# A change to a kernel

A Trainium2 kernel in raw Bass. Each change is traced through the code before it is run; then its result is given, and at the end why.

## The inputs

From the reference program:

~~~python
D_MODEL = 1024
BATCH = 1
SEQ = 512
DEPTH = 1
D_MIX = D_MODEL
D_A = D_MIX // 2
D_B = D_MIX - D_A
CHUNK = 128
H_A = 4
HD_A = D_A // H_A
H_B = 4
HD_B = D_B // H_B
CONV_W = 31
D_FF = 4 * D_MODEL
IN_COLS = 2 * D_A + 2 * D_B
EPS = 1e-6
HEAD_DIM = 64
DSA_HEADS = 8
DIFF_HEADS = 4
DIFF_DIM = 64
IDX_HEADS = 8
IDX_DIM = 64
TOPK_MAX = 256
D_FF_2 = 4 * D_MODEL
ROPE_THETA = 10000.0
Q_BLOCK = 128
NEG = -1e30
DSA_W = DSA_HEADS * HEAD_DIM
DIFF_W = DIFF_HEADS * 2 * DIFF_DIM
MIX_W = DSA_W + DIFF_W
IN_SIZES = (DSA_W, DSA_W, DSA_W,
            IDX_HEADS * IDX_DIM, IDX_DIM, IDX_HEADS,
            DIFF_W, DIFF_W, DIFF_W)
IN_COLS_2 = int(sum(IN_SIZES))
SPLIT_POINTS = tuple(int(v) for v in np.cumsum(IN_SIZES)[:-1])
f32 = jnp.float32
_drawn_inputs = setup_inputs
def setup_inputs(seed=0):
    out = dict(first_inputs(seed))
    for name, value in second_inputs(seed + 1).items():
        if name != "x":
            out[name + "_2"] = value
    return out
def setup_inputs(seed=0):
    import zlib
    import numpy as np
    out = dict(_drawn_inputs(seed))
    spreads = {}
    factors = {'sgu_ln_g': 9.54,
     'sgu_ln_b': 23.607,
     'conv_ln_b': 3.391,
     'g_post_mix_2': 3.989,
     'g_pre_mlp_2': 12.617,
     'g_post_mlp_2': 45.136,
     'g_diff_sub_2': 12.129,
     'lambda_q1_2': 43.528,
     'lambda_k1_2': 200.0,
     'lambda_q2_2': 2.781,
     'sgu_b': 3.059}
    for name, (base, spread) in spreads.items():
        noise = np.random.default_rng([zlib.crc32(name.encode()), seed]).standard_normal(out[name].shape)
        drawn = base * np.exp(spread * noise) if base else spread * noise
        out[name] = __import__('jax').numpy.asarray(drawn.astype(out[name].dtype))
    for name, factor in factors.items():
        out[name] = (out[name] * factor).astype(out[name].dtype)
    return out
~~~

## The kernel

This version passes the check below. Parts that the changes do not touch are left out, as marked.

~~~python
from contextlib import ExitStack
import math
import numpy as np
import concourse.bass as bass
from concourse import mybir
F32 = mybir.dt.float32
F32R = mybir.dt.float32r
ALU = mybir.AluOpType
ACT = mybir.ActivationFunctionType
P = 128
D = 1024
S = 512
KT = D // P
TB = S // P
FF = 4 * D
FT = FF // P
FH = FT // 2
TAPS = 31
PAD = TAPS - 1
POOL_TAPS = 10
HEADS = 8
HD = 64
# ... lines 23 to 25 left out
NEG = -1e30
TAKEN = -3e38
LAM_INIT = 0.8 - 0.6 * math.exp(0.0)
IDX_SCALE = (8 ** -0.5) * (64 ** -0.5)
# ... lines 30 to 35 stand in the diff
C_OUT1 = C_U + 4
C_FF1 = C_OUT1 + 8
C_IDXK = C_FF1 + 4 * FH
C_QI = C_IDXK + 1
# ... lines 40 to 43 left out
C_QK = C_VA + 4
C_OUT2 = C_QK + 8
C_FF2 = C_OUT2 + 8
CHUNKS = C_FF2 + 4 * FH
E_V, E_U, E_OUT1 = 8, 12, 16
E_FF1 = E_OUT1 + 16
E_P2 = E_FF1 + 2 * FH
# ... lines 51 to 56 left out
DIFF_TILES = DIFF_HEADS * TB
PAIRS = HEADS // 2
TILES = DIFF_TILES + PAIRS * TB
SPREAD_AT = {14: 0, 15: 1, 19: 2, 20: 3}
HIGH_AT = {16: 0, 17: 1, 19: 2, 20: 3}
# ... lines 62 to 67 stand in the diff
QK_EVICTED = (0, 0, 0, 1, 2, 3, 4, 6)
MOVES_AFTER = {C_QK + 10: 6, C_QK + 12: 7, C_QK + 13: 8, C_QK + 15: 9}
def part_at(n):
    if n < 10:
# ... lines 72 to 75 left out
def pieces_at(n):
    if n < min(PIECES):
        return range(0)
    first = sum(PIECES.get(m, 3) for m in range(min(PIECES), n))
    return range(first, first + PIECES.get(n, 3))
# ... lines 81 to 87 left out
def score_columns(n):
    tb = n % TB
    return slice(P, 3 * P) if tb == 1 else slice(0, (tb + 1) * P)
# ... lines 91 to 96 left out
for _name, _n in (("norm1", 8), ("norm2", 8), ("final", 8), ("pre_mix", 8), ("post_mix", 8),
                  ("pre_mlp", 8), ("conv_b", 4), ("conv_g", 4), ("conv_lb", 4),
                  ("diff_g", 1), ("sgu_g", 4), ("sgu_lb", 4), ("conv_w", 4 * TAPS)):
    COLS[_name] = _at
    _at += _n
# ... lines 102 to 107 stand in the diff
        place = [nc.sbuf_base + (-nc.sbuf_base) % 64]
        def size(shape):
            return 4 * int(np.prod(shape[1:]))
        def at(name, shape, dt, offset):
            return nc.alloc_sbuf_tensor_at(name, shape, dt, offset=offset)
        def sb(name, shape, dt=F32):
            offset = place[0]
            place[0] += size(shape) + (-size(shape)) % 32
            return at(name, shape, dt, offset)
        def sem(name):
            return ctx.enter_context(nc.semaphore(name))
        x = sb("x", [P, KT, S])
        xh_at = place[0]
        xh = sb("xh", [P, KT, S], F32R)
        xl_at = place[0]
# ... lines 123 to 128 stand in the diff
        ul_at = place[0]
        ul = sb("ul", [P, FH, S], F32R)
        ident = sb("ident", [P, P])
        ones = sb("ones", [P, P])
# ... lines 133 to 137 left out
        rb = sb("rb", [P, S])
        ss = sb("ss", [P, S])
        sq = [sb(f"sq{i}", [P, S]) for i in range(2)]
        sd = sb("sd", [P, 8])
        totals = sb("totals", [P, TB])
        row_squares = sb("row_squares", [P, 8])
        row_bias = sb("row_bias", [P, TB])
        row_factor = sb("row_factor", [P, 8])
# ... lines 146 to 152 stand in the diff
        mvs = sb("mvs", [P, TB, 8])
        stats = sb("stats", [P, TB, 8])
        max8 = sb("max8", [P, 3, 8])
        wnat = sb("wnat", [P, TB, 32])
# ... lines 157 to 160 left out
        nlam = sb("nlam", [P, 8])
        behind = place[0]
        half = FH // 2 * S * 4
        ug = at("ug", [P, 4, S], F32, uh_at + half)
# ... lines 165 to 170 left out
        rows = at("rows", [P, NROWS], F32, behind)
        mix_shift = at("mix_shift", [P, 4, P], F32, behind + 4 * NROWS)
        gpad = at("gpad", [P, 4, PAD + S], F32, behind + 7296)
        qi = at("qi", [P, 4, S], F32, uh_at)
        ka = at("ka", [P, 4, S], F32, uh_at)
        qd = at("qd", [P, 4, S], F32, uh_at + 8192)
        kd = at("kd", [P, 4, S], F32, uh_at + 16384)
        qa = at("qa", [P, 4, S], F32, uh_at + 24576)
        va = at("va", [P, TB, 512], F32, ul_at)
        vd = at("vd", [P, TB, 512], F32, ul_at + 8192)
        ropey = at("ropey", [P, 2, 2, S], F32, ul_at + 16384)
        probs4 = at("probs4", [P, 4, S], F32, ul_at + 24576)
        ym = at("ym", [P, KT, S], F32, uh_at + 8192)
        y0 = at("y0", [P, TB, 512], F32, behind)
        post = at("post", [P, D], F32, behind + 8192)
# ... lines 186 to 191 stand in the diff
        sinr = at("sinr", [P, S], F32, behind + 12288)
        probs5 = at("probs5", [P, S], F32, behind + 8192)
        probs6 = at("probs6", [P, S], F32, behind + 14336)
        probs = [probs4[:, i] for i in range(4)] + [probs5[:], probs6[:]]
        pT = [[tmp[3], vd[:, 0]], [tmb[2], vd[:, 1]]]
        turn_bank = [3, 0]
        relus = [sq[0], sq[1], tmb[2], tmp[3]]
        kept = [tmb[0], tmb[1], rb, vd[:, 2]]
        assert behind + 16384 <= nc.sbuf_usable_end, (behind + 16384, nc.sbuf_usable_end)
        bank = [ctx.enter_context(nc.psum_tensor(f"bank{i}", [P, S], F32)) for i in range(8)]
# ... lines 202 to 211 left out
        raw_loaded = [sem(f"raw_loaded{i}") for i in range(SLOTS)]
        high_ready, split_ready, chunk_done = sem("high_ready"), sem("split_ready"), sem("chunk_done")
# ... lines 214 to 216 left out
        sums_done, totals_ready, sd_ready, rn_ready, bc_done, bc_used = (
            sem("sums_done"), sem("totals_ready"), sem("sd_ready"), sem("rn_ready"), sem("bc_done"), sem("bc_used"))
        xh_ready, xl_ready, sq_ready, sq_added = sem("xh_ready"), sem("xl_ready"), sem("sq_ready"), sem("sq_added")
        xg_ready, x1_ready, part_done, conv_pool = sem("xg_ready"), sem("x1_ready"), sem("part_done"), sem("conv_pool")
        x1_kept, tap_ready, first_even_done = sem("x1_kept"), sem("tap_ready"), sem("first_even_done")
        evacuated, down_out = sem("evacuated"), sem("down_out")
        dve_chain = sem("dve_chain")
        sig_ready, glu_ready, conv_step = sem("sig_ready"), sem("glu_ready"), sem("conv_step")
        centered, cm_ready, head_sq, silu_ready = (
            sem("centered"), sem("cm_ready"), sem("head_sq"), sem("silu_ready"))
        u_ready, v_stats, v_std, v_factor, v_normed = (
            sem("u_ready"), sem("v_stats"), sem("v_std"), sem("v_factor"), sem("v_normed"))
        mix_sums, mix_shifts, mixed, mix_shifted, mix_used = (
            sem("mix_sums"), sem("mix_shifts"), sem("mixed"), sem("mix_shifted"), sem("mix_used"))
# ... lines 231 to 236 stand in the diff
        tables_scaled, rope_step, rope_ready = sem("tables_scaled"), sem("rope_step"), sem("rope_ready")
        rope_moved = [sem("rope_moved_even"), sem("rope_moved_odd")]
        ki_ready, ki_moved, wi_transposed, wnat_ready = (
            sem("ki_ready"), sem("ki_moved"), sem("wi_transposed"), sem("wnat_ready"))
        logit_done, relu_out, score_step, top_step = (
            sem("logit_done"), sem("relu_out"), sem("score_step"), sem("top_step"))
        scores_done, shifted, exp_done, probs_ready, turned, pT_ready, pv_done, o_kept = (
            sem("scores_done"), sem("shifted"), sem("exp_done"), sem("probs_ready"), sem("turned"),
            sem("pT_ready"), sem("pv_done"), sem("o_kept"))
        lam_exp, eps_scaled = sem("lam_exp"), sem("eps_scaled")
        ym_gained, y_scaled, x4_ready, x4_kept = (
            sem("ym_gained"), sem("y_scaled"), sem("x4_ready"), sem("x4_kept"))
        post_loaded, x4_turned, x4_moved, rows_done = (
            sem("post_loaded"), sem("x4_turned"), sem("x4_moved"), sem("rows_done"))
        first_squares, first_bias, first_gained, last_squares, last_root, last_factor, last_gained, first_scaled = (
# ... lines 252 to 257 stand in the diff
        @block.sync
        def _(sp):
            stream = a["wstream"]
            for k in range(KT):
                if k == 0:
                    sp.dma_start(raw[0][:, 0:512], stream[0][:, 0:512]).then_inc(half_loaded, 16)
                sp.dma_start(x[:, k], a["xT"][k]).then_inc(x_loaded[k], 16)
                if k == 3:
                    sp.dma_start(raw[0][:, 512:], stream[0][:, 512:]).then_inc(raw_loaded[0], 16)
                if k == 4:
                    sp.dma_start(raw[1][:], stream[1]).then_inc(raw_loaded[1], 16)
            for c in (2, 3):
                sp.dma_start(raw[c][:], stream[c]).then_inc(raw_loaded[c], 16)
            def load_rounds(first, last):
                with sp.Fori(first, last) as i:
                    for c in range(SLOTS):
                        sp.wait_ge(split_ready, i * SLOTS + (c - SLOTS + 1))
                        sp.dma_start(raw[c][:], stream[bass.ds(i * SLOTS + c, 1), :, :].rearrange("a p n -> (a p) n")
                                     ).then_inc(raw_loaded[c], 16)
            def load(n):
                sp.wait_ge(split_ready, n - SLOTS + 1)
                sp.dma_start(raw[n % SLOTS][:], stream[n]).then_inc(raw_loaded[n % SLOTS], 16)
            def move_rope(g, dst, m):
                sp.wait_ge(rope_ready, g + 1)
                if g == 7:
                    sp.wait_ge(logit_done, 24)
                for hh in range(4):
                    for part in range(2):
                        p0 = 64 * (hh % 2) + 32 * part
# ... lines 287 to 293 stand in the diff
                    g = MOVES_AFTER[n]
                    move_rope(g, (qa, ka)[g % 2], (g - 6) // 2)
            load_rounds(moving + 3, CHUNKS // SLOTS)
            for n in range(CHUNKS // SLOTS * SLOTS, CHUNKS):
                load(n)
            def store(t, d):
                ds = slice(512 * d, 512 * d + 512)
                sp.dma_start(a["out"][t][:, ds], x4rows[:, t, ds]).then_inc(stored, 16)
            for t in range(TB):
                sp.wait_ge(result, t + 1)
                store(t, 1)
                if t:
                    sp.wait_ge(pool_result, t)
# ... lines 307 to 311 left out
        def _(pool):
# ... lines 313 to 327 left out
            def high(c):
                nc.gpsimd.tensor_scalar(wh[c][:], raw[c][:], 1.0, 1.0, ALU.mult, ALU.mult).then_inc(high_ready, 1)
            def low(c):
                nc.gpsimd.tensor_tensor(wl[c][:], raw[c][:], wh[c][:].bitcast(F32), ALU.subtract
                                        ).then_inc(split_ready, 1)
# ... lines 333 to 354 left out
            def split_rounds(first, last):
                with pool.Fori(first, last) as i:
                    for c in range(SLOTS):
                        pool.wait_ge(raw_loaded[c], i * 16 + 16)
                        pool.wait_ge(chunk_done, i * SLOTS + (c - SLOTS + 1))
                        pool.sem_inc(slot_open, 1)
                        high(c)
                        pool.wait_ge(high_ready, i * SLOTS + (c + 1))
                        low(c)
# ... lines 364 to 382 left out
            def conv_taps(n):
                for t in range(pool_taps[0], pool_taps[0] + n):
                    src, w = gpad[:, 3, t:t + S], col("conv_w", 3 * TAPS + t)
# ... lines 386 to 396 left out
            def x4_squares():
# ... lines 398 to 400 left out
                for k in range(2, KT):
                    pool.wait_ge(sq_ready, done + k + 1)
                    pool.wait_ge(sq_added, done + k)
                    nc.gpsimd.tensor_tensor(ss[:], ss[:], sq[k % 2][:], ALU.add).then_inc(sq_added, 1)
# ... lines 405 to 408 left out
                           C_OUT1 + 3: (lambda: head_low(1), ),
                           C_OUT1 + 4: (lambda: conv_taps(POOL_TAPS - 8),),
                           C_OUT1 + 6: (lambda: head_low(2),)}
            for n in range(SLOTS, C_FF1):
# ... lines 413 to 420 stand in the diff
                    head_low2(0)
                    head_low2(1)
            split_rounds(last_round + 1, (C_FF2 + 3) // SLOTS)
            second_round = (C_FF2 + 3) // SLOTS
# ... lines 425 to 428 left out
            split_rounds(second_round + 1, CHUNKS // SLOTS)
# ... lines 430 to 436 left out
        def _(pe):
            mm = nc.tensor.matmul
            def three(out, wh_, wl_, mh, ml, start, stop):
                mm(out, wh_, mh, start=start, stop=False)
                mm(out, wh_, ml, start=False, stop=False)
                return mm(out, wl_, mh, start=False, stop=stop)
            def chunk_transposed(s, out, mh, ml, operand=None, tiles0=0, start=True, stop=True, hooks={},
                                 tokens=slice(0, S)):
                for k in range(8):
                    if operand is not None:
                        pe.wait_ge(operand[0], operand[1] + k + 1)
                    ks = slice(k * P, k * P + P)
                    last = three(out, wh[s][:, ks], wl[s][:, ks], mh[:, tiles0 + k, tokens], ml[:, tiles0 + k, tokens],
                                 start and k == 0, stop and k == 7)
                    if k in hooks:
                        hooks[k]()
                last.then_inc(chunk_done, 1)
# ... lines 454 to 473 left out
            def several(n0, banks, tiles0, between=None, evacuated_before=None, lag=0):
                for turn in range(8 + lag * (len(banks) - 1)):
                    for c, b in enumerate(banks):
# ... lines 477 to 480 left out
                        ks = slice(k * P, k * P + P)
# ... lines 482 to 516 left out
            def head_sums(h):
                at = 4 * (h % 2)
# ... lines 519 to 666 left out
            def feed_first(c0, e0, xl0, i, squares, together, between=None):
                several(c0, range(together), xl0, between, evacuated_before=e0 - 4)
                sums_at, spread_at = (0, 2) if i == 5 else (2, 4)
                norms = {sums_at: lambda: norm_sums(i, ss, 0, sq_added, squares),
                         spread_at: lambda: norm_spread(i)}
                for c in range(together, 4):
                    pe.wait_ge(split_ready, c0 + c + 1)
                    pe.wait_ge(evacuated, e0 + c - 3)
# ... lines 675 to 688 stand in the diff
                        pe.wait_ge(split_ready, dn0 + c + 1)
                        if kk == 0 and h:
                            pe.wait_ge(down_out, 8 * h + o - 1)
                        chunk_transposed((dn0 + c) % SLOTS, bank[4 + o][:], uh, ul, tiles0=8 * kk,
                                         operand=(ul_ready, ul0 + h * FH + 8 * kk) if o == 0 else None,
                                         start=kk == 0, stop=kk == 1)
                    with pe.Fori(1, 4) as r:
                        for c in range(4):
                            o, kk = divmod(c, 2)
                            pe.wait_ge(split_ready, r * 4 + (dn0 + c + 1))
                            if kk == 0:
                                pe.wait_ge(down_out, r * 2 + (8 * h + o - 1))
# ... lines 701 to 828 left out
            def project_part(c, k0, k1):
                out, slot = bank[QK_BANKS[c]], (C_QK + c) % SLOTS
# ... lines 831 to 833 left out
                for k in range(k0, k1):
                    ks = slice(k * P, k * P + P)
# ... lines 836 to 910 left out
            for h in range(2):
                up0 = C_FF2 + 2 * FH * h
# ... lines 913 to 924 left out
        def _(act):
# ... lines 926 to 1030 left out
            for k in range(KT):
                act.wait_ge(x1_ready, k + 1)
                A(xh[:, k], x1_bank[k % 4][:], ACT.Copy, scale=col("norm2", k)).then_inc(xh_ready, 1)
                A(x[:, k], x1_bank[k % 4][:], ACT.Copy).then_inc(x1_kept, 1)
                act.wait_ge(x1_kept, k + 1)
# ... lines 1036 to 1041 stand in the diff
                for h in range(2):
                    with act.Fori(0, FH // 4) as r:
                        for c in range(4):
                            act.wait_ge(evacuated, r * 4 + (e0 + h * FH + c + 1))
                            if u0 or h:
                                act.wait_ge(ul_ready, r * 4 + (u0 + h * FH + c - 3))
# ... lines 1048 to 1054 stand in the diff
                A(xh[:, k], x[:, k], ACT.Copy, scale=fgp[:, k:k + 1]).then_inc(xh_ready, 1)
                square(x[:, k])
                square(x[:, k], scale=col("final", k))
# ... lines 1058 to 1060 left out
            act.wait_ge(lam_dots, 2)
            A(nlam[:, 2:4], nlam[:, 0:2], ACT.Exp).then_inc(lam_exp, 1)
            act.wait_ge(tables_scaled, 2)
            norm_rb(6, rb)
            norm_rb(7, rb2)
            def move_rope(g, dst, m):
# ... lines 1067 to 1109 left out
            def exp(n):
                diff, h, tb = tile_of(n)
                N = (tb + 1) * P
                for e in range(2):
                    slot = 2 * (n % 3) + e
# ... lines 1115 to 1143 left out
            def step(n):
# ... lines 1145 to 1169 left out
                if n > DIFF_TILES + TB and n % TB == 1 or n == TILES:
                    pair = (n - DIFF_TILES - 1) // TB - (n != TILES)
# ... lines 1172 to 1230 left out
        def _(dve):
            V = nc.vector
            chain = [0]
            def link(ins):
                chain[0] += 1
                ins.then_inc(dve_chain, 1)
                dve.wait_ge(dve_chain, chain[0])
            def mul(out, p, q):
                return V.tensor_tensor(out, p, q, ALU.mult)
# ... lines 1240 to 1300 left out
            def conv(taps):
                for i in range(steps[0], steps[0] + taps):
                    j, t = DVE_TAPS[i]
                    first = t - (POOL_TAPS if j == 3 else 0)
# ... lines 1305 to 1308 left out
                    acc = conv_acc[i % 2][:]
                    src = gpad[:, j, t:t + S]
# ... lines 1311 to 1317 left out
                    else:
                        out = (conv_o if t % 2 else conv_a)[:, j % 2] if t >= TAPS - 2 else acc
                        ins = V.scalar_tensor_tensor(out=out, in0=src, scalar=w, in1=acc, op0=ALU.mult, op1=ALU.add)
# ... lines 1321 to 1497 left out
            def hidden(h, e0, u0, up0, b0=0):
                with dve.Fori(0, FH // 4) as r:
                    for c in range(4):
                        dve.wait_ge(chunk_done, r * 4 + (up0 + c + 1))
                        if u0 or h:
                            dve.wait_ge(uh_ready, r * 4 + (u0 + h * FH + c - 3))
                        V.scalar_tensor_tensor(out=tmp[c][:], in0=bank[b0 + c][:], scalar=0.0, in1=rb[:], op0=ALU.max,
                                               op1=ALU.mult).then_inc(evacuated, 1)
                        dve.wait_ge(uh_ready, r * 4 + (u0 + h * FH + c + 1))
# ... lines 1507 to 1530 stand in the diff
                    add_square(ss, True)
                    add_square(ss2, True)
# ... lines 1533 to 1542 stand in the diff
            link(mul(stats[:, 0, 0:4], rn[:, 0:4], NB[:, 4:8]))
            mul(rn[:, 4:8], stats[:, 0, 0:4], rn[:, 0:4]).then_inc(second_mean, 1)
            dve.wait_ge(sd_ready, 8)
            link(V.reciprocal(stats[:, 1, 0:4], sd[:, 4:8]))
            mul(rn1[:], stats[:, 1, 0:4], rn[:, 0:4]).then_inc(rn_ready, 2)
            dve.wait_ge(bc_done, 7)
            dve.wait_ge(tables_loaded, 32)
            mul(cosr[:], cosr[:], NB[:]).then_inc(tables_scaled, 1)
            mul(sinr[:], sinr[:], NB[:]).then_inc(tables_scaled, 1)
            dve.wait_ge(tables_scaled, 2)
            dve.wait_ge(lam_dots, 2)
            dve.wait_ge(chunk_done, C_IDXK + 1)
# ... lines 1555 to 1591 left out
            def index_scores(i0):
                for i in range(i0, i0 + 4):
# ... lines 1594 to 1600 left out
                    else:
                        dve.wait_ge(score_step, i)
                        ins = V.scalar_tensor_tensor(out=work[:, tb, 0:N], in0=relus[i % 4][:, 0:N], scalar=w,
# ... lines 1604 to 1652 left out
            def shift(n):
# ... lines 1654 to 1658 left out
                for e in range(2):
                    slot = 2 * (n % 3) + e
                    dve.wait_ge(scores_done, 2 * (n + (tb == 0)) + e + 1)
                    V.tensor_tensor_reduce(out=probs[slot][:, 0:N], in0=bank[4 + e][:, score_columns(n)], in1=m,
                                           scale=-ATT_SCALE, scalar=3e38, op0=ALU.add, op1=ALU.min,
                                           accum_out=soft[:, slot:slot + 1]).then_inc(shifted, 1)
            def normalise(n):
                diff, h, tb = tile_of(n)
                N = (tb + 1) * P
                slot = 2 * (n % 3)
# ... lines 1669 to 1689 left out
            def step(n):
# ... lines 1691 to 1718 left out
                if n > DIFF_TILES + TB and n % TB == 2:
                    pair = (n - DIFF_TILES) // TB - 1
# ... lines 1721 to 1818 left out
def kernel(**inputs):
# ... lines 1820 to 1825 left out
    def tiles(w, n):
# ... lines 1827 to 1843 left out
    at = np.cumsum([0, 512, 512, 512, 512, 64, 8, 512, 512, 512])
# ... lines 1845 to 1858 left out
    rows = [f["sgu_b"], f["lambda_q1_2"], f["lambda_k1_2"], f["lambda_q2_2"],
# ... lines 1860 to 1881 left out
~~~

## The check

Each version is built for the chip and then run in the instruction-level simulator with its race detector on. The run must end, and the outputs must be finite and agree with the reference within bounds. A version can fail by a data race, a semaphore race, a deadlock, NaN or inf, wrong values, a read of memory that it has not written, or a refusal by the build. The simulator fills memory that was never written with NaN and refuses most reads of bytes that still belong to an earlier tile.

## Change 1, to the kernel above

~~~diff
--- before.py
+++ after.py
@@ -30,6 +30,10 @@
 ATT_SCALE = 64 ** -0.5
 SLOTS = 4
 WARM_MIDDLE = 3
+Q = S // 2
+EARLY = slice(0, Q)
+LATE = slice(Q, S)
+PLAIN = 8
 C_GLU = 0
 C_V = C_GLU + 8
 C_U = C_V + 4
@@ -62,6 +66,7 @@
 LOW_AT = {20: 2, 21: 3}
 X3_FROM = 22
 PIECES = {20: 2, 21: 2, 24: 2, 27: 2, 30: 2, 31: 2, 32: 2}
+T_AFTER = (1, 2, 4, 5)
 OUT2_BANKS = (0, 6, 2, 3)
 X1_BANKS = (4, 5, 6, 3)
 QK_BANKS = (0, 1, 2, 0, 1, 2, 0, 2)
@@ -102,6 +107,18 @@
 NCOLS = _at
 ROW_BS, ROW_LAM = 0, S
 NROWS = S + 4 * HD
+def pair_runs():
+    return ((0, PLAIN), (FH // 2 - PLAIN // 2, 2 * FH))
+def pairs_of(h):
+    first, at = pair_runs()[h]
+    last = (FH // 2 - PLAIN // 2) if h == 0 else first + FH // 2
+    return range(first, last)
+def chunk_of(p):
+    first, at = pair_runs()[0 if p < FH // 2 - PLAIN // 2 else 1]
+    return C_FF1 + at + 2 * (p - first)
+def tile_pair(p):
+    f = chunk_of(p) - C_FF1
+    return f if f < FH else f - FH
 def build(nc, a):
     ctx = ExitStack()
     with ctx:
@@ -123,6 +140,7 @@
         xl = sb("xl", [P, KT, S], F32R)
         raw = [sb(f"raw{i}", [P, 1024]) for i in range(SLOTS)]
         wh = [sb(f"wh{i}", [P, 1024], F32R) for i in range(SLOTS)]
+        wl_at = place[0]
         wl = [sb(f"wl{i}", [P, 1024], F32R) for i in range(SLOTS)]
         uh_at = place[0]
         uh = sb("uh", [P, FH, S], F32R)
@@ -146,7 +164,9 @@
         rn = sb("rn", [P, 8])
         rn1 = sb("rn1", [P, TB])
         fgp = sb("fgp", [P, KT])
+        tmp_at = place[0]
         tmp = [sb(f"tmp{i}", [P, S]) for i in range(4)]
+        tmb_at = place[0]
         tmb = [sb(f"tmb{i}", [P, S]) for i in range(4)]
         ss2 = tmp[2]
         rb2 = ss
@@ -186,6 +206,13 @@
         x4b = at("x4b", [P, 4, TB, KT, 32], F32, xh_at)
         x4r = at("x4r", [P, TB, KT, 4, 32], F32, xl_at)
         x4rows = x4r[:].rearrange("p t k b j -> p t (k b j)")
+        pair_buffer3 = at("pair_buffer3", [P, S], F32, wl_at - 2048)
+        first_product = at("first_product", [P, Q], F32, wl_at + 3 * 4096 + 2048)
+        second_sum = at("second_sum", [P, Q], F32, wl_at + 3 * 4096 + 3072)
+        t_high = [at(f"t_high{i}", [P, 4, Q], F32R, o) for i, o in
+                  enumerate((behind, behind + 8192, tmb_at, tmp_at))]
+        t_low = [at(f"t_low{i}", [P, 4, Q], F32R, o + 4096) for i, o in
+                 enumerate((behind, behind + 8192, tmb_at, tmp_at))]
         work = at("work", [P, TB, S], F32, behind)
         ki = at("ki", [P, S], F32, behind + 8192)
         cosr = at("cosr", [P, S], F32, behind + 10240)
@@ -231,6 +258,11 @@
         mixa_high, mixa_low, mixb_high, mixb_low = (
             sem("mixa_high"), sem("mixa_low"), sem("mixb_high"), sem("mixb_low"))
         square_ready, uh_ready, ul_ready = sem("square_ready"), sem("uh_ready"), sem("ul_ready")
+        scaled_part, t_made, t_rounded, t_ready = (
+            sem("scaled_part"), sem("t_made"), sem("t_rounded"), sem("t_ready"))
+        sum_made, sum_rounded, sum_ready = sem("sum_made"), sem("sum_rounded"), sem("sum_ready")
+        product_done, product_kept, part_added = sem("product_done"), sem("product_kept"), sem("part_added")
+        raised = sem("raised")
         natural_done, even_out_done = sem("natural_done"), sem("even_out_done")
         gain_ready, second_mean, lam_dots, x3_ready = (
             sem("gain_ready"), sem("second_mean"), sem("lam_dots"), sem("x3_ready"))
@@ -252,6 +284,12 @@
             sem("first_squares"), sem("first_bias"), sem("first_gained"), sem("last_squares"), sem("last_root"),
             sem("last_factor"), sem("last_gained"), sem("first_scaled"))
         result, pool_result, stored = sem("result"), sem("pool_result"), sem("stored")
+        pair_buffers = [sq[0][:], sq[1][:], ss[:], pair_buffer3[:]]
+        def pair_buffer(p, i):
+            return pair_buffers[2 * (p % 2) + i]
+        def chunk_tile(p):
+            f = chunk_of(p) - C_FF1
+            return f if f < FH else f - FH
         def col(name, k, n=1):
             return cols[:, COLS[name] + k:COLS[name] + k + n]
         block = ctx.enter_context(nc.Block())
@@ -287,7 +325,14 @@
                         sp.dma_start(dst[p0:p0 + 32, 2 * m + hh // 2], ropey[32 * hh:32 * hh + 32, g % 2, part]
                                      ).then_inc(rope_moved[g % 2], 16)
             moving = (C_OUT2 - 1) // SLOTS
-            load_rounds(1, moving)
+            load_rounds(1, (C_FF1 + PLAIN + SLOTS) // SLOTS)
+            for h in range(2):
+                first, last = chunk_of(pairs_of(h)[0]), chunk_of(pairs_of(h)[-1]) + 2
+                for n in range(first + SLOTS, last + SLOTS):
+                    sp.wait_ge(sum_made, 4 * (pairs_of(h)[0] + (n - SLOTS - first) // 2 + 1))
+                    load(n)
+                following = C_FF1 + 2 * FH if h == 0 else moving * SLOTS
+                load_rounds((last + SLOTS) // SLOTS, (following + SLOTS) // SLOTS if h == 0 else moving)
             for n in range(moving * SLOTS, moving * SLOTS + 3 * SLOTS):
                 load(n)
                 if n in MOVES_AFTER:
@@ -413,8 +458,47 @@
                 split_chunk(n)
                 for job in after_chunk.get(n, ()):
                     job()
+            def split_pair(p):
+                n = chunk_of(p)
+                a, b = raw[n % SLOTS], raw[(n + 1) % SLOTS]
+                alone = p == pairs_of(0 if n < C_FF1 + FH else 1)[0]
+                pool.wait_ge(raw_loaded[n % SLOTS], 16 * (n // SLOTS + 1))
+                if alone:
+                    pool.wait_ge(chunk_done, n - 3)
+                else:
+                    pool.wait_ge(product_done, 6 * (p - 1) + 2)
+                nc.gpsimd.tensor_scalar(wh[0][:], a[:], 1.0, 1.0, ALU.mult, ALU.mult).then_inc(high_ready, 1)
+                pool.wait_ge(high_ready, n + 1)
+                nc.gpsimd.tensor_tensor(wl[0][:, 0:512], a[:, 0:512], wh[0][:, 0:512].bitcast(F32), ALU.subtract)
+                nc.gpsimd.tensor_tensor(wl[0][:, 512:], a[:, 512:], wh[0][:, 512:].bitcast(F32), ALU.subtract
+                                        ).then_inc(split_ready, 1)
+                pool.wait_ge(raw_loaded[(n + 1) % SLOTS], 16 * ((n + 1) // SLOTS + 1))
+                pool.wait_ge(chunk_done, n)
+                nc.gpsimd.tensor_scalar(wh[3][:, 0:512], b[:, 512:], 1.0, 1.0, ALU.mult, ALU.mult
+                                        ).then_inc(high_ready, 1)
+                pool.wait_ge(high_ready, n + 2)
+                nc.gpsimd.tensor_tensor(wl[3][:, 0:512], b[:, 512:], wh[3][:, 0:512].bitcast(F32), ALU.subtract
+                                        ).then_inc(split_ready, 1)
+            def split_behind(n0, p, tiles):
+                for c in range(SLOTS):
+                    n = n0 + c
+                    pool.wait_ge(raw_loaded[c], 16 * (n // SLOTS + 1))
+                    if c < 3:
+                        pool.wait_ge(product_done, 6 * p + 2 * c + 2)
+                    else:
+                        pool.wait_ge(chunk_done, n0)
+                        pool.wait_ge(ul_ready, tiles)
+                    high(c)
+                    pool.wait_ge(high_ready, n + 1)
+                    low(c)
             last_round = (C_OUT2 + 3) // SLOTS
-            split_rounds(C_FF1 // SLOTS, last_round)
+            split_rounds(C_FF1 // SLOTS, (C_FF1 + PLAIN) // SLOTS)
+            for h in range(2):
+                for p in pairs_of(h):
+                    split_pair(p)
+                n0 = C_FF1 + 2 * FH * h + FH
+                split_behind(n0, pairs_of(h)[-1], FH * (h + 1))
+                split_rounds(n0 // SLOTS + 1, n0 // SLOTS + FH // SLOTS if h == 0 else last_round)
             for n in range(last_round * SLOTS, last_round * SLOTS + SLOTS):
                 split_chunk(n)
                 if n == C_OUT2 + 3:
@@ -675,14 +759,63 @@
                     if c == 3 and i == 5:
                         pe.wait_ge(xl_ready, xl0 + KT)
                     chunk_transposed((c0 + c) % SLOTS, bank[c][:], xh, xl, hooks=norms if c == together else {})
+            def product(out, slot, part, mh, ml):
+                for k in range(4):
+                    ks = slice(512 * part + k * P, 512 * part + k * P + P)
+                    last = three(out, wh[slot][:, ks], wl[slot][:, ks], mh(k), ml(k), k == 0, k == 3)
+                return last
+            def pair(p, e, alone):
+                n = chunk_of(p)
+                out = [bank[(7 * (p - pairs_of(0 if n < C_FF1 + FH else 1)[0]) + i) % 5][:, EARLY] for i in range(7)]
+                pe.wait_ge(split_ready, n + 1)
+                if alone:
+                    pe.wait_ge(evacuated, e - 3)
+                else:
+                    pe.wait_ge(part_added, 5 * p - 3)
+                product(out[0], 0, 0, lambda k: xh[:, k, EARLY], lambda k: xl[:, k, EARLY]).then_inc(product_done, 1)
+                if alone:
+                    pe.wait_ge(evacuated, e - 2)
+                else:
+                    pe.wait_ge(part_added, 5 * p - 2)
+                product(out[1], 0, 1, lambda k: xh[:, 4 + k, EARLY], lambda k: xl[:, 4 + k, EARLY]
+                        ).then_inc(product_done, 1)
+                if p == 0:
+                    pe.wait_ge(t_ready, 16)
+                pe.wait_ge(sum_ready, 4 * p + 1)
+                if alone:
+                    pe.wait_ge(evacuated, e - 1)
+                else:
+                    pe.wait_ge(part_added, 5 * p)
+                product(out[2], 1, 1, lambda k: t_high[1][:, k], lambda k: t_low[1][:, k]).then_inc(product_done, 1)
+                pe.wait_ge(sum_ready, 4 * p + 2)
+                pe.wait_ge(evacuated, e if alone else e - 1)
+                product(out[3], 1, 0, lambda k: t_high[0][:, k], lambda k: t_low[0][:, k]).then_inc(product_done, 1)
+                pe.wait_ge(sum_ready, 4 * p + 3)
+                pe.wait_ge(evacuated, e)
+                if alone and p:
+                    pe.wait_ge(down_out, 8)
+                product(out[4], 2, 0, lambda k: t_high[2][:, k], lambda k: t_low[2][:, k]).then_inc(product_done, 1)
+                pe.wait_ge(sum_ready, 4 * p + 4)
+                pe.wait_ge(product_kept, p + 1)
+                product(out[5], 2, 1, lambda k: xh[:, 4 + k, LATE], lambda k: xl[:, 4 + k, LATE]
+                        ).then_inc(product_done, 1)
+                pe.wait_ge(split_ready, n + 2)
+                pe.wait_ge(part_added, 5 * p + 1)
+                product(out[6], 3, 0, lambda k: t_high[3][:, k], lambda k: t_low[3][:, k]).then_inc(chunk_done, 2)
             def feed_forward(c0, e0, ul0):
                 for h in range(2):
                     up0 = c0 + 2 * FH * h
-                    with pe.Fori(1 - h, FH // 4) as r:
-                        for c in range(4):
-                            pe.wait_ge(split_ready, r * 4 + (up0 + c + 1))
-                            pe.wait_ge(evacuated, r * 4 + (e0 + h * FH + c - 3))
-                            chunk_transposed((up0 + c) % SLOTS, bank[c][:], xh, xl)
+                    if h == 0:
+                        for c in range(4, PLAIN):
+                            pe.wait_ge(split_ready, up0 + c + 1)
+                            pe.wait_ge(evacuated, e0 + c - 3)
+                            chunk_transposed((up0 + c) % SLOTS, bank[c % 4][:], xh, xl)
+                    for p in pairs_of(h):
+                        pair(p, e0 + tile_pair(p), p == pairs_of(h)[0])
+                    if h == 0:
+                        pe.wait_ge(part_added, 5 * pairs_of(h)[-1] + 3)
+                    else:
+                        pe.wait_ge(evacuated, e0 + 2 * FH - 1)
                     dn0 = up0 + FH
                     for c in range(4):
                         o, kk = divmod(c, 2)
@@ -1036,6 +1169,74 @@
                 square(x[:, k])
             norm_sd(5)
             norm_rb(5, rb)
+            def squared(f, src, out, previous=None):
+                A(uh[:, f % FH], src, ACT.Square).then_inc(uh_ready, 1)
+                if previous is not None:
+                    act.wait_ge(ul_ready, previous)
+                A(out, src, ACT.Square).then_inc(square_ready, 1)
+            def scaled_parts(k):
+                act.wait_ge(t_ready, 4 * k)
+                A(bank[4][:, EARLY], x[:, k, EARLY], ACT.Copy, scale=col("norm2", k)).then_inc(scaled_part, 1)
+                A(bank[5][:, EARLY], x[:, 4 + k, LATE], ACT.Copy, scale=col("norm2", 4 + k)).then_inc(scaled_part, 1)
+            def t_round(k):
+                for i, (t, src) in enumerate(((0, bank[4][:, EARLY]), (2, bank[5][:, EARLY]),
+                                              (1, bank[4][:, LATE]), (3, bank[5][:, LATE]))):
+                    act.wait_ge(t_made, 4 * k + (2 if i < 2 else i + 1))
+                    A(t_high[t][:, k], src, ACT.Copy).then_inc(t_rounded, 1)
+            def sum_round(p, i):
+                n = chunk_of(p)
+                alone = p == pairs_of(0 if n < C_FF1 + FH else 1)[0]
+                slot, part, made = ((1, 1, 2), (1, 0, 1), (2, 0, 4), (2, 1, 3))[i]
+                act.wait_ge(sum_made, 4 * p + made)
+                if alone:
+                    act.wait_ge(chunk_done, n - 3 + slot)
+                else:
+                    act.wait_ge(product_done, 6 * (p - 1) + 3 + i)
+                A(wh[slot][:, 512 * part:512 * part + 512], bank[7 - made % 2][:], ACT.Copy).then_inc(sum_rounded, 1)
+            def keep_product(p):
+                first = pairs_of(0 if p < FH // 2 - PLAIN // 2 else 1)[0]
+                act.wait_ge(product_done, 6 * p + 1)
+                if p > first:
+                    act.wait_ge(part_added, 5 * p - 3)
+                A(first_product[:], bank[7 * (p - first) % 5][:, EARLY], ACT.Copy).then_inc(product_kept, 1)
+            def raise_tile(p, i):
+                f = chunk_tile(p) + i
+                act.wait_ge(evacuated, E_FF1 + f + 1)
+                A(pair_buffer(p, i), pair_buffer(p, i), ACT.Relu).then_inc(raised, 1)
+                act.wait_ge(raised, 2 * p + i + 1)
+                A(uh[:, f % FH], pair_buffer(p, i), ACT.Square).then_inc(uh_ready, 1)
+            def square_tile(p, i):
+                f = chunk_tile(p) + i
+                act.wait_ge(ul_ready, f)
+                A(bank[5][:], pair_buffer(p, i), ACT.Square).then_inc(square_ready, 1)
+            for c in range(PLAIN):
+                act.wait_ge(evacuated, E_FF1 + c + 1)
+                A(uh[:, c], sq[c % 2][:], ACT.Square).then_inc(uh_ready, 1)
+                A(sq[c % 2][:], sq[c % 2][:], ACT.Square).then_inc(square_ready, 1)
+                if c in T_AFTER:
+                    scaled_parts(T_AFTER.index(c))
+                    t_round(T_AFTER.index(c))
+                if c == PLAIN - 2:
+                    for i in range(4):
+                        sum_round(0, i)
+            for h in range(2):
+                run = pairs_of(h)
+                if h:
+                    for i in range(4):
+                        sum_round(run[0], i)
+                    act.wait_ge(down_out, 8)
+                for p in run:
+                    keep_product(p)
+                    if p > run[0]:
+                        square_tile(p - 1, 1)
+                    if p < run[-1]:
+                        for i in range(4):
+                            sum_round(p + 1, i)
+                    raise_tile(p, 0)
+                    square_tile(p, 0)
+                    raise_tile(p, 1)
+                square_tile(run[-1], 1)
+            act.wait_ge(chunk_done, C_FF1 + 3 * FH)
             act.dma_start(cosr[:], a["cos"]).then_inc(tables_loaded, 16)
             act.dma_start(sinr[:], a["sin"]).then_inc(tables_loaded, 16)
             def hidden(e0, u0):
@@ -1048,7 +1249,6 @@
                             A(tmb[c][:], tmp[c][:], ACT.Square).then_inc(square_ready, 1)
                             A(uh[:, bass.ds(r * 4 + c, 1), :].rearrange("p a n -> p (a n)"), tmp[c][:], ACT.Square
                               ).then_inc(uh_ready, 1)
-            hidden(E_FF1, 0)
             act.wait_ge(gain_ready, 1)
             for k in range(KT):
                 act.wait_ge(down_out, 8 + k + 1)
@@ -1507,24 +1707,156 @@
                         V.tensor_tensor(ul[:, bass.ds(r * 4 + c, 1), :].rearrange("p a n -> p (a n)"), tmb[c][:],
                                         uh[:, bass.ds(r * 4 + c, 1), :].rearrange("p a n -> p (a n)").bitcast(F32),
                                         ALU.subtract).then_inc(ul_ready, 1)
-            def down_loop(dn0, acc):
-                with dve.Fori(0, 4) as r:
-                    for o in range(2):
-                        dve.wait_ge(chunk_done, r * 4 + (dn0 + 2 * o + 2))
-                        dst = acc[:, bass.ds(r * 2 + o, 1), :].rearrange("p a n -> p (a n)")
-                        V.tensor_tensor(dst, bank[4 + o][:], dst, ALU.add).then_inc(down_out, 1)
-            def down_tile(k, dn0, acc, done0):
-                dve.wait_ge(chunk_done, dn0 + 2 * k + 2)
-                dve.wait_ge(down_out, done0)
-                V.tensor_tensor(acc[:, k], bank[4 + k % 2][:], acc[:, k], ALU.add).then_inc(down_out, 1)
-            hidden(0, E_FF1, 0, C_FF1)
-            down_loop(C_FF1 + FH, x)
-            hidden(1, E_FF1, 0, C_FF1 + 2 * FH)
+            def lam_products():
+                link(mul(tmp[0][:, 0:HD], rows[:, ROW_LAM:ROW_LAM + HD], rows[:, ROW_LAM + HD:ROW_LAM + 2 * HD]))
+                V.reduce_sum(nlam[:, 0:1], tmp[0][:, 0:HD], mybir.AxisListType.X).then_inc(lam_dots, 1)
+                link(mul(tmp[1][:, 0:HD], rows[:, ROW_LAM + 2 * HD:ROW_LAM + 3 * HD], rows[:, ROW_LAM + 3 * HD:]))
+                V.reduce_sum(nlam[:, 1:2], tmp[1][:, 0:HD], mybir.AxisListType.X).then_inc(lam_dots, 1)
+                dve.wait_ge(lam_dots, 2)
+            def t_sums(k):
+                first, second = x[:, k], x[:, 4 + k]
+                g1, g2 = col("norm2", k), col("norm2", 4 + k)
+                t1, t2, t3, t4 = bank[4][:, EARLY], bank[4][:, LATE], bank[5][:, EARLY], bank[5][:, LATE]
+                def scaled_less(out, src, gain, other):
+                    V.scalar_tensor_tensor(out=out, in0=src, scalar=gain, in1=other, op0=ALU.mult, op1=ALU.subtract
+                                           ).then_inc(t_made, 1)
+                def t_rest(t, src, rounded):
+                    dve.wait_ge(t_rounded, 4 * k + rounded)
+                    V.tensor_tensor(t_low[t][:, k], src, t_high[t][:, k].bitcast(F32), ALU.subtract
+                                    ).then_inc(t_ready, 1)
+                dve.wait_ge(scaled_part, 2 * k + 2)
+                scaled_less(t1, first[:, LATE], g1, t1)
+                scaled_less(t3, first[:, LATE], g1, t3)
+                dve.wait_ge(t_made, 4 * k + 2)
+                t_rest(0, t1, 1)
+                scaled_less(t2, second[:, LATE], g2, t1)
+                t_rest(2, t3, 2)
+                dve.wait_ge(t_made, 4 * k + 3)
+                t_rest(1, t2, 3)
+                scaled_less(t4, second[:, EARLY], g2, t2)
+                dve.wait_ge(t_made, 4 * k + 4)
+                t_rest(3, t4, 4)
+            def raws(p):
+                n = chunk_of(p)
+                return raw[n % SLOTS], raw[(n + 1) % SLOTS]
+            def weight_sums_first(p):
+                ra, rbw = raws(p)
+                n = chunk_of(p)
+                for m in (n, n + 1):
+                    dve.wait_ge(raw_loaded[m % SLOTS], 16 * (m // SLOTS + 1))
+                if p:
+                    dve.wait_ge(sum_ready, 4 * p)
+                V.tensor_tensor(bank[6][:], rbw[:, 0:512], rbw[:, 512:], ALU.add).then_inc(sum_made, 1)
+                dve.wait_ge(sum_made, 4 * p + 1)
+                V.tensor_tensor(bank[7][:], bank[6][:], ra[:, 0:512], ALU.subtract).then_inc(sum_made, 1)
+            def weight_sums_last(p):
+                ra, rbw = raws(p)
+                dve.wait_ge(sum_ready, 4 * p + 2)
+                V.tensor_tensor(bank[6][:], ra[:, 512:], bank[7][:], ALU.subtract).then_inc(sum_made, 1)
+                V.tensor_tensor(bank[7][:], bank[7][:], rbw[:, 512:], ALU.subtract).then_inc(sum_made, 1)
+            def weight_rest(p, i):
+                slot, part, made = ((1, 1, 2), (1, 0, 1), (2, 0, 4), (2, 1, 3))[i]
+                at = slice(512 * part, 512 * part + 512)
+                dve.wait_ge(sum_made, 4 * p + made)
+                dve.wait_ge(sum_rounded, 4 * p + i + 1)
+                V.tensor_tensor(wl[slot][:, at], bank[7 - made % 2][:], wh[slot][:, at].bitcast(F32), ALU.subtract
+                                ).then_inc(sum_ready, 1)
+            def product_bank(p, i):
+                first = pairs_of(0 if p < FH // 2 - PLAIN // 2 else 1)[0]
+                return bank[(7 * (p - first) + i) % 5][:, EARLY]
+            def first_corner(p):
+                dve.wait_ge(product_done, 6 * p + 2)
+                dve.wait_ge(product_kept, p + 1)
+                V.tensor_tensor(pair_buffer(p, 0)[:, EARLY], product_bank(p, 1), first_product[:], ALU.add
+                                ).then_inc(part_added, 1)
+            def second_product(p):
+                dve.wait_ge(product_done, 6 * p + 3)
+                V.tensor_tensor(second_sum[:], product_bank(p, 2), first_product[:], ALU.add).then_inc(part_added, 1)
+            def fifth_product(p):
+                dve.wait_ge(product_done, 6 * p + 4)
+                dve.wait_ge(part_added, 5 * p + 2)
+                V.tensor_tensor(pair_buffer(p, 0)[:, LATE], product_bank(p, 3), second_sum[:], ALU.add
+                                ).then_inc(part_added, 1)
+            def seventh_product(p):
+                dve.wait_ge(product_done, 6 * p + 5)
+                V.tensor_tensor(pair_buffer(p, 1)[:, EARLY], product_bank(p, 4), second_sum[:], ALU.add
+                                ).then_inc(part_added, 1)
+                dve.wait_ge(part_added, 5 * p + 3)
+                V.tensor_tensor(pair_buffer(p, 1)[:, LATE], product_bank(p, 4), pair_buffer(p, 0)[:, LATE], ALU.add
+                                ).then_inc(part_added, 1)
+            def third_product(p):
+                dve.wait_ge(product_done, 6 * p + 6)
+                dve.wait_ge(part_added, 5 * p + 5)
+                out = pair_buffer(p, 0)[:, LATE]
+                V.tensor_tensor(out, product_bank(p, 5), out, ALU.add).then_inc(evacuated, 1)
+            def fourth_product(p):
+                dve.wait_ge(chunk_done, chunk_of(p) + 2)
+                dve.wait_ge(part_added, 5 * p + 4)
+                out = pair_buffer(p, 1)[:, EARLY]
+                V.tensor_tensor(out, product_bank(p, 6), out, ALU.add).then_inc(evacuated, 1)
+            def rest_of_tile(f, src):
+                dve.wait_ge(square_ready, f + 1)
+                V.tensor_tensor(ul[:, f % FH], src, uh[:, f % FH].bitcast(F32), ALU.subtract).then_inc(ul_ready, 1)
+            def scaled_down(k, n0, done0):
+                dve.wait_ge(chunk_done, n0 + 2 * k + 2)
+                link(mul(bank[4 + k % 2][:], bank[4 + k % 2][:], rb[:]))
+                V.tensor_tensor(x[:, k], bank[4 + k % 2][:], x[:, k], ALU.add).then_inc(down_out, 1)
+            lam_products()
+            link(mul(rb[:], rb[:], rb[:]))
+            for c in range(PLAIN):
+                dve.wait_ge(chunk_done, C_FF1 + c + 1)
+                V.tensor_scalar(sq[c % 2][:], bank[c % 4][:], 0.0, None, ALU.max).then_inc(evacuated, 1)
+                rest_of_tile(c, sq[c % 2][:])
+                if c in T_AFTER:
+                    t_sums(T_AFTER.index(c))
+                if c == PLAIN - 2:
+                    weight_sums_first(0)
+                    weight_rest(0, 0)
+                    weight_rest(0, 1)
+                    weight_sums_last(0)
+                    weight_rest(0, 2)
+                    weight_rest(0, 3)
+            def pair_run(run):
+                for p in run:
+                    following = p < run[-1]
+                    first_corner(p)
+                    if following:
+                        weight_sums_first(p + 1)
+                    second_product(p)
+                    if p > run[0]:
+                        rest_of_tile(chunk_tile(p - 1) + 1, bank[5][:])
+                    fifth_product(p)
+                    if following:
+                        weight_rest(p + 1, 0)
+                        weight_rest(p + 1, 1)
+                    seventh_product(p)
+                    if following:
+                        weight_sums_last(p + 1)
+                    third_product(p)
+                    if following:
+                        weight_rest(p + 1, 2)
+                    fourth_product(p)
+                    if following:
+                        weight_rest(p + 1, 3)
+                    rest_of_tile(chunk_tile(p), bank[5][:])
+                rest_of_tile(chunk_tile(run[-1]) + 1, bank[5][:])
+            pair_run(pairs_of(0))
+            second = pairs_of(1)[0]
+            for k in range(KT):
+                scaled_down(k, C_FF1 + FH, 0)
+                if k == KT - 2:
+                    weight_sums_first(second)
+                    weight_rest(second, 0)
+                    weight_rest(second, 1)
+                    weight_sums_last(second)
+                    weight_rest(second, 2)
+                    weight_rest(second, 3)
+            pair_run(pairs_of(1))
             link(V.tensor_scalar(diff_gain[:], col("diff_g", 0), 1.0 - LAM_INIT, None, ALU.mult))
             mul(fgp[:], col("final", 0, 8), col("pre_mix", 0, 8)).then_inc(gain_ready, 1)
             dve.wait_ge(gain_ready, 1)
             for k in range(KT):
-                down_tile(k, C_FF1 + 3 * FH, x, 8)
+                scaled_down(k, C_FF1 + 3 * FH, 8)
                 low_part(k, x[:, k], fgp[:, k:k + 1])
                 if k == 0:
                     dve.wait_ge(uh_ready, 2 * FH)
@@ -1533,10 +1865,6 @@
                 else:
                     add_square(ss, False)
                     add_square(ss2, False)
-            link(mul(tmp[0][:, 0:HD], rows[:, ROW_LAM:ROW_LAM + HD], rows[:, ROW_LAM + HD:ROW_LAM + 2 * HD]))
-            V.reduce_sum(nlam[:, 0:1], tmp[0][:, 0:HD], mybir.AxisListType.X).then_inc(lam_dots, 1)
-            link(mul(tmp[1][:, 0:HD], rows[:, ROW_LAM + 2 * HD:ROW_LAM + 3 * HD], rows[:, ROW_LAM + 3 * HD:]))
-            V.reduce_sum(nlam[:, 1:2], tmp[1][:, 0:HD], mybir.AxisListType.X).then_inc(lam_dots, 1)
             dve.wait_ge(sd_ready, 7)
             dve.wait_ge(bc_done, 6)
             link(V.reciprocal(rn[:, 0:4], sd[:, 0:4]))
~~~

### Trace

1. The diff in order.
 - Constants Q=256, EARLY/LATE, PLAIN=8, T_AFTER, and helpers numbering 12 pairs.
 - `wl_at`, `tmp_at`, `tmb_at`; overlays `pair_buffer3`, `first_product`, `second_sum`, `t_high`, `t_low`.
 - Ten semaphores, `pair_buffers`, `chunk_tile`.
 - SP: loads gated by `sum_made`.
 - Pool: `split_pair`, `split_behind`.
 - PE: seven products per pair in banks 0-4.
 - ACT: rounding, relu and squares through bank 5; later table loads.
 - DVE: T sums in banks 4/5, weight sums in 6/7, product sums, `scaled_down`; the lambda products move earlier; `down_loop` and `down_tile` go.

2. Numbering. C_FF1=24, FH=16, E_FF1=32. `pairs_of(0)`=0..3, chunks 32..39, tiles 8..15. `pairs_of(1)`=4..11, chunks 56..71, tiles 16..31. Both runs start on slot 0.

3. SP. `load_rounds(1, 9)` loads 4..35. Chunk 36 waits `sum_made` 4 and `split_ready` 33; chunk 43 waits 16 and 40. Rounds 11..14 load 44..59. Chunk 60 waits `sum_made` 20, chunk 75 waits 48. Both readers of raw, Pool and DVE, are covered.

4. Overlays. `pair_buffer3` is wh[3][:,512:]; `first_product` and `second_sum` fill wl[3][:,512:] (2048 bytes). Pairs use only columns 0:512 of slot 3. Could chunk 31 or 55 still be read there? The first write waits for `product_done` of a later PE instruction, and matmuls complete in program order by the Trainium skill's TensorE page. Afterwards `split_behind` refills slot 3 only after `ul_ready` 16 or 32, when every tile is finished.

5. T area. `t_high[0]` covers `rows` at `behind`. `lam_products` reads rows first and waits `lam_dots` 2. Its tmp[0] and tmp[1] lie under `t_high[3]`, which ACT writes only after `t_made`. `cosr` and `sinr` overlap t_low[1], and ACT waits `chunk_done` 72, the end of pair 11. That closes.

6. Algebra. Sums: S1=b0+b1, S2=S1-a0, third a1-S2=S4, fourth S2-b1=b0-a0=-S3. T1=B12-B11, T2=B22-T1, then B12-B22=-T3 and B21-T2=-T4. Products: a0·B11, a1·B21, S2·T2, S1·T1, (-S3)(-T3), S4·B22, b1·(-T4). Buffer 0 gets P1+P2 and P1+P6+P5+P3; buffer 1 gets P1+P6+P7-P4' (sign already folded) and P1+P6+P5+P7. `seventh_product` reads buffer 0 LATE before `third_product` adds S4·B22, which waits `part_added` 5p+5. All four corners are right.

7. Slot placement. `sum_round` puts made 2 in slot 1 part 1, made 1 in slot 1 part 0, made 4 in slot 2 part 0, made 3 in slot 2 part 1. PE reads (1,1) with t[1], (1,0) with t[0], (2,0) with t[2], (2,1) with LATE xh. These match step 6.

8. Product banks, reuse every five. Pair p product 0 replaces the previous product 2: `part_added` 5p-3. Product 1: 5p-2. Product 2: 5p. Product 3 waits `evacuated` e-1, product 4 waits e. Product 5 replaces product 0 after `product_kept`, and product 6 replaces product 1 after 5p+1. Pair 0 starts after banks 0..3 are evacuated (e-3..e), and bank 4 waits `t_ready` 16. Pair 4 follows a down pass that waited `ul_ready` 16, and bank 4 also waits `down_out` 8. No reuse is open.

9. Down pass. Pair 3 uses banks 1,2,3,4,0,1,2, so bank 4 is read by `fifth_product`; PE waits `part_added` 18, exactly that. Pair 11 starts at 49%5=4 and its sixth product is again bank 4; the wait is `evacuated` E+31, its `third_product`. Bank 5 is first written after all 16 operand tiles, so its last square has been read.

10. Can ACT and DVE meet in one bank, which the PSUM page calls a collision even for reads? In the T phase DVE reads bank 4 after `t_rounded` 1 while ACT reads bank 5; ACT's bank-4 LATE read waits `t_made` 3, and DVE is then on bank 5 until `t_rounded` 3. Sums: ACT goes 7,6 then 7,6, DVE trails by one `sum_rounded`, and `weight_sums_last` waits `sum_ready` 4p+2. Bank 5 alternates through `ul_ready` and `square_ready`. Closed.

11. Liveness, middle pair p=1. First corner needs the keep, which needs `part_added` 2, already there. Sums for p=2 need chunks 36/37, hence `sum_made` 4 and `split_ready` 34, both from pair 0. ACT's four roundings wait `product_done` 9..12, each reached before DVE needs it; the third needs `weight_sums_last`, issued after `seventh_product`. Fourth product needs split 36, from Pool after `chunk_done` 34. For pair 4, DVE prepares at k=6 and ACT waits `chunk_done` 54 and 55; PE's chunk 54 needs `down_out` 6, and 7 exist. The last pair skips all following work on both sides. No cycle.

12. Pair buffers. sq serves even pairs, ss and `pair_buffer3` odd ones. Reuse at p follows `rest_of_tile` of p-2's second tile. Relu in place starts after `evacuated`, and `raised` orders the next read.

13. Scaling. Relu without rb, squared, then times rb² after the down product: the factor is per token, so it commutes. `rb` is read by DVE before the first `chunk_done` wait; the old `hidden` had no rb wait of its own after that count either, so the ordering line lies in lines left out earlier.

14. Operands. Each two-input DVE op has at most one PSUM input; Pool touches only SBUF; fp32 goes into PSUM. F32R writes keep the existing forms. No sequential SBUF allocation is added.

15. Unseen. `split_rounds` does `pool.sem_inc(slot_open, 1)`; the 24 pair chunks and 8 chunks behind them no longer do. A waiter on an absolute count past C_FF1 would hang, but none is printed. Users of the removed `down_tile` or `down_loop` elsewhere are likewise not printed.

16. Weighing. No printed line fails. The riskiest new access is `first_product` and `pair_buffer3` inside slot 3, closed by `product_done` going in and `ul_ready` coming out. The missing `slot_open` increments are the residual doubt, towards a hang. The forecast is a pass.

Verdict before the run: it passes the check (chance of passing: 70 in 100).

### Result

The version passed the check.

## Why change 1 passed

A near version failed with a data race:

~~~text
PsumBankConflict: PSUM bank conflict (core 0): PE WRITE(bank4) and the earlier DVE READ(bank4) both use PSUM bank 4, partitions 0-31, and nothing orders them: the earlier instruction is DVE instruction #339 and engine PE is only synchronized with DVE instructions through #336.
Prior Instruction I-9131 : DVE TensorTensor wait:S[part_added]>=17 out=[dt.float32@ss_74_set+256:[[512, 128], [1, 256]]] in=[dt.float32@bank4_set:[[512, 128], [1, 256]], dt.float32@second_sum_128_set:[[256, 128], [1, 256]]] op=AluOpType.add  update:S[part_added]++1
[cut]
~~~

From that version to this one:

~~~diff
--- before.py
+++ after.py
@@ -812,5 +812,9 @@
                             chunk_transposed((up0 + c) % SLOTS, bank[c % 4][:], xh, xl)
                     for p in pairs_of(h):
-                        pair(p, e0 + h * FH + tile_pair(p), p == pairs_of(h)[0])
+                        pair(p, e0 + tile_pair(p), p == pairs_of(h)[0])
+                    if h == 0:
+                        pe.wait_ge(part_added, 5 * pairs_of(h)[-1] + 3)
+                    else:
+                        pe.wait_ge(evacuated, e0 + 2 * FH - 1)
                     dn0 = up0 + FH
                     for c in range(4):
~~~

The easiest place to break is the handover of `bank[4]` from the pair run to the down pass.

Product banks follow `(7 * (p - first) + i) % 5`. For pair 3, product 3 lands in (21+3)%5 = 4, and `fifth_product(3)` reads it. The down pass starts at `bank[4 + o]` with o=0. In the first half its `down_out` wait is skipped. Its operand wait starts at tile 0, ready long before, so neither orders that read.

The near version's message shows this. The named DVE read of bank4 waits `part_added`>=17 = 5·3+2 and increments `part_added`, which is `fifth_product(3)`. PE was synchronized with DVE only through #336, while the read is #339.

The added `pe.wait_ge(part_added, 5 * pairs_of(h)[-1] + 3)` is 18, exactly that read's own increment. In the second half, pair 11's product 5 is (49+5)%5 = 4, read by `third_product`. The wait `e0 + 2 * FH - 1` = 63 is its increment.

The collision rule is in the Trainium skill's PSUM page; that nothing orders the pair is from the message.

The other changed line matters too: `tile_pair` already returns 16 for pair 4. The old `e0 + h * FH + tile_pair(p)` would ask `evacuated` 61 when only 48 can exist, a hang (not run).

On a chip. No chip run of this version is shown, and a pass in the simulator leaves that open.

The trace in hindsight. The forecast was right. Step 9 decided it: it found both handovers of bank 4, 18 for pair 3 and E+31 for pair 11. Step 8's reuse counts also hold on a recount.

False steps:
- Step 1, "Ten semaphores": eleven are added, `raised` being the eleventh.
- Step 5, "`cosr` and `sinr` overlap t_low[1]": `cosr` at `behind + 10240` lies in `t_high[1]`; only `sinr` is in `t_low[1]`. The same `chunk_done` 72 wait covers both.

Step 13 left the ordering of `rb` to left-out lines, and step 15 left waiters on `slot_open` and users of the removed helpers open. The pass settles these for the simulator only.

To carry over. When a loop that rotates PSUM banks by a modulus is followed by a phase with fixed banks, compute which product last used each fixed bank, and check that the next phase's first write waits for that product's reader in each half.
